# A change to a kernel

A Trainium2 kernel in Tile. Each change is traced through the code before it is run; then its result is given, and at the end why.

## The inputs

From the reference program:

~~~python
D_MODEL = 1024
BATCH = 1
SEQ = 256
DEPTH = 1
N_MEM = 256
EPS = 1e-6
S5_WIDTH = D_MODEL // 2
S5_GROUP = 16
S5_GROUPS = S5_WIDTH // S5_GROUP
S5_STATE = 64
DT_MIN = 1e-3
DT_MAX = 1e-1
M_WIDTH = D_MODEL // 2
M_HEADS = 4
M_HEAD_DIM = M_WIDTH // M_HEADS
M_CONV = 4
M_CHUNK = 128
X_HEADS = 4
X_HEAD_DIM = D_MODEL // X_HEADS
D_FF = ((8 * D_MODEL // 3 + 255) // 256) * 256
FFN_CONV = 3
IN_WIDTHS = (S5_WIDTH, M_WIDTH, M_WIDTH, M_WIDTH, M_WIDTH, M_HEADS, M_HEADS, 2 * D_MODEL)
IN_WIDTH = sum(IN_WIDTHS)
DEPTH_2 = 2
Q_BLOCK = 128
LN_EPS = 1e-5
RMS_EPS = 1e-5
N_BUCKETS = 32
MAX_DISTANCE = 2048
N_BIAS_COLS = 16
A_HEADS = 4
A_QK = 64
A_V = 128
B_PAIRS = ((128, 1), (512, 4), (2048, 16))
B_HEADS = 4
B_DIM = 64
C_HEADS = 8
C_KV_GROUPS = 2
C_DIM = 64
CMP_LEN = 32
CMP_STRIDE = 16
CMP_HIDDEN = 256
SLC_BLOCK = 64
SLC_TOP_N = 16
SLC_Q_CHUNK = 32
WIN_SIZE = 512
D_HEADS = 8
D_Q_LORA = 384
D_KV_LORA = 256
D_NOPE = 64
D_ROPE = 32
D_V = 64
ROPE_THETA = 10000.0
CONV_W = 3
def setup_inputs(seed=0):
    out = dict(first_inputs(seed))
    for name, value in second_inputs(seed + 1).items():
        if name != "x":
            out[name + "_2"] = value
    return out
def setup_inputs(seed=0):
    import zlib
    import numpy as np
    out = dict(_drawn_inputs(seed))
    spreads = {}
    factors = {'s5_lam_re': 64.0,
     's5_lam_im': 41.72,
     's5_b_re': 60.504,
     's5_b_im': 59.528,
     's5_c_re': 58.384,
     's5_c_im': 59.496,
     's5_log_dt': 43.184,
     's5_b_glu': 8.0,
     'm_conv_b': 8.0,
     'm_b_i': 8.0,
     'm_norm_g': 4.997,
     'b_gate': 8.0,
     'x_norm_g': 8.0,
     'mem_norm_g': 8.0,
     'f_norm_g': 3.629,
     'f_conv_b': 7.372,
     'ev_lambda_2': 3.395,
     'ev_subln_2': 8.0,
     'od_cmp_pe_2': 8.0,
     'od_q_norm_2': 8.0,
     'od_kv_norm_2': 8.0,
     'ffn_conv_b_2': 8.0}
    for name, (base, spread) in spreads.items():
        noise = np.random.default_rng([zlib.crc32(name.encode()), seed]).standard_normal(out[name].shape)
        drawn = base * np.exp(spread * noise) if base else spread * noise
        out[name] = jnp.asarray(drawn.astype(out[name].dtype))
    for name, factor in factors.items():
        out[name] = (out[name] * factor).astype(out[name].dtype)
    return out
~~~

## The kernel

This version passes the check below. Parts that the changes do not touch are left out, as marked.

~~~python
import itertools
import math
from contextlib import ExitStack
import numpy as np
import concourse.bacc as bacc
import concourse.bass as bass
import concourse.tile as tile
from concourse import mybir
from concourse.bass_utils import run_bass_kernel_spmd
F32 = mybir.dt.float32
F32R = mybir.dt.float32r
AF = mybir.ActivationFunctionType
ALU = mybir.AluOpType
AX = mybir.AxisListType
PSUM = bass.MemoryType.PSUM
DRAM = bass.MemoryType.DRAM
P = 128
S = 256
D = 1024
NEG = -1.0e30
E32 = float(np.float32(math.e))
ECOR = math.e / E32 - 1.0
DFF = 2816
NFF = DFF // P
ALPHA = 4.0 ** 0.25
LAM_INIT = 0.8 - 0.6 * math.exp(-0.3 * 0)
MAGIC = 12582912.0
WPRI = 300
NRAW = 7
NRMS = 12
ORDER = ("kv0 ks w0 q w1 c0 tm c1 ckv kr CS0 CS1 CO0 kn CS2 CO1 CS3 CO2 kd CO3 cq uk uv uq DS0 DS1 DO0 DS2 DO1 DS3 "
         "DO2 DO3").split()
EORDER = ("aq av keep AS0 AS1 AO0 AO1 bq0 bq1 bq2 BS0 bv1 BS1 an bv0 bv2 BO0 BO1").split()
RA = 4
RG = 3
NROD = 7
WXB = 2
LPRI = 600
def bucket(dist):
    n = np.maximum(dist, 0)
    nf = np.maximum(n, 1).astype(np.float32)
    large = 16 + (np.log(nf / np.float32(16)) / np.float32(math.log(2048 / 16)) * np.float32(16)).astype(np.int32)
    return np.where(n < 16, n, np.minimum(large, 31))
def column_orders():
# ... lines 45 to 72 left out
    o["ev_fm"], o["ev_tm"] = fm, tm
    up = []
    for n in range(NFF):
        up += r(n * 128, 128) + r(DFF + n * 128, 128)
    o["ff_up"] = up
    return o
def chunked(w, C, cols=None, rows=None):
    w = np.asarray(w)
    if rows is not None:
        w = w[rows]
    if cols is not None:
        w = w[:, cols]
    K, N = w.shape
    kt = K // P
    return np.ascontiguousarray(
        w.reshape(kt, P, N // C, C).transpose(2, 1, 0, 3).reshape(N // C, P, kt * C))
def fcol(v):
    v = np.asarray(v).reshape(-1)
    return np.ascontiguousarray(v.reshape(-1, P).T)
def fcols(m):
    m = np.asarray(m)
    t, n = m.shape
    return np.ascontiguousarray(m.reshape(t, n // P, P).transpose(2, 1, 0).reshape(P, -1))
class Pack:
    def __init__(self):
        self.parts, self.off, self.n = [], {}, 0
    def add(self, name, arr):
        arr = np.asarray(arr)
        full = np.zeros((P, arr.shape[1]), np.float32)
        full[: arr.shape[0]] = arr
        self.off[name] = (self.n, arr.shape[1])
        self.n += arr.shape[1]
        self.parts.append(full)
    def array(self):
        return np.ascontiguousarray(np.concatenate(self.parts, axis=1))
def host_arrays(i):
    g = {k: np.asarray(v) for k, v in i.items()}
    o = column_orders()
    A = {}
# ... lines 112 to 155 left out
    pk.add("m_bif", np.tile(np.concatenate([g["m_b_i"][0], g["m_b_f"][0]])[None], (P, 1)))
# ... lines 157 to 167 left out
    pk.add("lam", np.tile(g["ev_lambda_2"].reshape(1, 256), (P, 1)))
# ... lines 169 to 176 left out
    ps = Pack()
# ... lines 178 to 192 left out
    one = np.ones((64, S), np.float32)
# ... lines 194 to 219 left out
    for h in range(4):
        for p in range(3):
            sel[1 + p, 8 + h * 3 + p] = 1.0
            tcols.append(4 + 4 * p + h)
    A["btab"] = np.ascontiguousarray(np.concatenate(
        [np.concatenate([g["rel_bias_2"][:, tcols], sel], axis=0), oh], axis=1))
    return A, (pk.off, ps.off, po.off, pe_.off)
def program(tc, nc, a, offs, dump=lambda n, t: None):
    with ExitStack() as ctx:
        _program(ctx, tc, nc, a, offs, dump)
def _program(ctx, tc, nc, a, offs, dump):
    V, ACT, G, PE = nc.vector, nc.scalar, nc.gpsimd, nc.tensor
    off_c, off_s, off_o, off_e = offs
    pool = lambda st, name, bufs, **k: st.enter_context(tc.tile_pool(name=name, bufs=bufs, **k))
# ... lines 234 to 246 left out
    def T(pl, shape, tag, dt=F32, **k):
        cnt[0] += 1
        return pl.tile(list(shape), dt, tag=tag, name="%s_%d" % (tag, cnt[0]), **k)
    mult, add, sub = ALU.mult, ALU.add, ALU.subtract
    stt = V.scalar_tensor_tensor
    tt = V.tensor_tensor
# ... lines 253 to 257 left out
    C = {k: consts[:, o:o + n] for k, (o, n) in off_c.items()}
# ... lines 259 to 264 left out
    G.memset(zero, 0.0)
    ebase = T(cp, [P, 16], "ebase")
    G.memset(ebase, E32)
    def bc(ap, shape):
        return ap.to_broadcast(list(shape))
    def pexp(x, shape, tag):
        n = shape[-1]
        assert len(shape) == 2
        r = T(sm, shape, tag)
        G.tensor_tensor(r, ebase[:shape[0], :n], x, op=ALU.pow)
        c = T(sm, shape, tag + "c")
        ts(c, x, ECOR, 1.0, op0=mult, op1=add)
        tt(r, r, c, op=mult)
        return r
    def wload(name, i, c0=0, c1=None):
        src = a[name][i]
        src = src[:, c0:src.shape[-1] if c1 is None else c1]
        n = src.shape[-1]
        with tc.high_priority(WPRI):
            raw = T(wr, [P, n], "raw")
            nc.sync.dma_start(raw, src)
            hi, lo = [T(next(wp[s]), [P, n], s, F32R) for s in ("hi", "lo")]
            ACT.copy(hi, raw)
            tt(lo, raw, hi, op=sub)
        return hi, lo
    def fm_mm(ps, w, kt, cw, c0, xh, xl, start=True, stop=True, skip=False):
        hi, lo = w
        for k in range(kt):
            o = k * cw + c0
            mm(ps, hi[:, o:o + P], xh[:, k, :], start=start and k == 0, stop=False, skip_group_check=skip)
            mm(ps, hi[:, o:o + P], xl[:, k, :], start=False, stop=False, skip_group_check=skip)
            mm(ps, lo[:, o:o + P], xh[:, k, :], start=False, stop=stop and k == kt - 1, skip_group_check=skip)
    def tm_mm(ps, w, ks, cw, tok, xh, xl, start=True, stop=True, skip=False):
        hi, lo = w
        t = slice(tok * P, tok * P + P)
        for j, k in enumerate(ks):
            wsl = slice(j * cw, (j + 1) * cw)
            mm(ps, xh[:, k, t], hi[:, wsl], start=start and j == 0, stop=False, skip_group_check=skip)
            mm(ps, xh[:, k, t], lo[:, wsl], start=False, stop=False, skip_group_check=skip)
            mm(ps, xl[:, k, t], hi[:, wsl], start=False, stop=stop and j == len(ks) - 1, skip_group_check=skip)
    class Two:
        def __init__(self, *tiles):
            self.tiles = tiles
        def __getitem__(self, ix):
            return self.tiles[ix[1]][ix[0], ix[2]]
    def gemm_pairs(name, pairs, kt, xh, xl, evac, cw=P, single=None, raw=None, join=False, ahead=None, ring=None,
                   joint=None):
        for j, pr in enumerate(pairs):
            early_ = 0 if raw is None else min(2, raw["tiles"])
            apart = early_ == 1 or (single is not None and j == len(pairs) - 1)
            if early_ == 2:
                rps = raw["banks"](2)
                for n in range(2):
                    fm_mm(rps[n], wload(name, 2 * pr + n), kt, P, 0, raw["h"], raw["l"])
                evac(j, raw["fix"](rps))
                continue
            pl_, tag_ = next(ring) if ring and not apart else (pg, "g")
            ps = T(pl_, [P, 2, S], tag_) if not apart else None
            for n in range(2):
                nt = 2 * pr + n
                per = cw // P
                if n < early_:
                    rps = raw["banks"](1)
                    fm_mm(rps[0], wload(name, nt), kt, P, 0, raw["h"], raw["l"])
                    continue
                if nt % per == 0:
                    segs = [(k, min(8, kt - k)) for k in range(0, kt, 8)]
                    if ahead:
                        segs, ws = ahead.pop(0)
                    else:
                        ws = [wload(name, nt // per, k * cw, (k + m) * cw) for k, m in segs]
                if early_:
                    pn = T(pa, [P, S], "a")
                else:
                    pn = T(pg, [P, S], "g") if apart else ps[:, n, :]
                for (k, m), w in zip(segs, ws):
                    fm_mm(pn, w, m, cw, (nt % per) * P, xh[:, k:], xl[:, k:],
                          start=k == 0 and (apart or not join or n == 0), stop=k + m == kt, skip=join)
                if apart and not early_:
                    single(nt, pn)
            if early_:
                evac(j, Two(raw["fix"](rps)[:, 0, :], pn))
            elif not apart:
                evac(j, ps)
    def fm_joint(ps, w, ks, X, first, last):
        hi, lo = w
        f2 = ps.rearrange("p a s -> p (a s)")
        for j, k in enumerate(ks):
            o = slice(j * P, j * P + P)
            mm(f2, hi[:, o], X[:, k].rearrange("p a s -> p (a s)"), start=first and j == 0, stop=False,
               skip_group_check=True)
            mm(ps[:, 0, :], lo[:, o], X[:, k, 0, :], start=False, stop=last and j == len(ks) - 1,
               skip_group_check=True)
    def gemm_joint(name, kt, X, joint, single, ring):
        xh, xl = X[:, :, 0, :], X[:, :, 1, :]
        for nt in range(8):
            segs = [range(k, min(k + 8, kt)) for k in range(0, kt, 8)]
            if nt == 7:
                pn = T(pg, [P, S], "g")
            else:
                pl_, tag_ = next(ring)
                pn = T(pl_, [P, 2, S], tag_)
            for ks in segs:
                w = wload(name, nt, ks[0] * P, (ks[-1] + 1) * P)
                if nt == 7:
                    fm_mm(pn, w, len(ks), P, 0, xh[:, ks[0]:], xl[:, ks[0]:], start=ks[0] == 0, stop=ks[-1] + 1 == kt)
                else:
                    fm_joint(pn, w, ks, X, ks[0] == 0, ks[-1] + 1 == kt)
            (single if nt == 7 else joint)(nt, pn)
    def gemm32(name, pairs, kt, x32, evac, cw=256):
        for j, pr in enumerate(pairs):
            ps = T(pg, [P, 2, S], "g")
            with tc.high_priority(WPRI):
                raw = T(wr, [P, kt * cw], "raw")
                nc.sync.dma_start(raw, a[name][pr])
            for n in range(2):
                for k in range(kt):
                    o = k * cw + n * P
                    mm(ps[:, n, :], raw[:, o:o + P], x32[:, k, :], start=k == 0, stop=k == kt - 1)
            evac(j, ps)
    def gemm_tm(name, ch, xh, xl, evac, cw=256):
        for j, c in enumerate(ch):
            if cw == 256:
# ... lines 388 to 392 left out
            for k0 in range(0, 8, step):
                k1 = min(8, k0 + step)
                w = wload(name, c, cw * k0, cw * k1)
                for t in range(2):
                    tm_mm(pt[t], w, range(k0, k1), cw, t, xh, xl,
                          start=k0 == 0 and (t == 0 or cw > 256), stop=k1 == 8, skip=cw == 256)
            evac(j, ps if cw == 256 else pt)
    def col_sums(st, groups):
        total = sum(len(lst) for lst in groups)
        seen = 0
        todo = [list(g) for g in groups]
        while any(todo):
            for c, lst in enumerate(todo):
                if not lst:
                    continue
                p = lst.pop(0)
                seen += 1
                for b in range(2):
                    mm(st[:, 2 * c + b:2 * c + b + 1], p[:, b * P:(b + 1) * P], ones[:, 0:1],
                       start=seen == 1 and b == 0, stop=seen == total and b == 1, skip_group_check=True)
    def pair_sums(pieces, st, col):
        for b in range(2):
            lst = [(p, n) for p, w in pieces for n in range(w)]
            for k, (p, n) in enumerate(lst):
                mm(st[:, col + b:col + b + 1], p[:, n, b * P:(b + 1) * P], ones[:, 0:1],
                   start=k == 0, stop=k == len(lst) - 1)
    def tiles(x, kt):
        n = kt - 2 if kt > 4 else 0
        out = [x[:, k:k + 2, :] for k in range(0, n, 2)]
        return out, [x[:, k, :] for k in range(n, kt)]
    def folded(pairs, singles):
        if not pairs:
            return list(singles)
        acc = T(tp, [P, 2, S], "sqa", bufs=2)
        G.tensor_tensor(acc, pairs[0], pairs[1], op=add)
        for p in pairs[2:]:
            tt(acc, acc, p, op=add)
        one = acc[:, 0, :]
        tt(one, one, acc[:, 1, :], op=add)
        for p in singles[:-1]:
            tt(one, one, p, op=add)
        return [one, singles[-1]]
    def squares(x, kt):
        pairs, singles = tiles(x, kt)
        o1, o2 = [], []
        for p in pairs:
            sq = T(tp, [P, 2, S], "sq", bufs=3)
            act(sq, p, AF.Square)
            o1.append(sq)
        for p in singles:
            sq = T(tp, [P, S], "sq1", bufs=2)
            act(sq, p, AF.Square)
            o2.append(sq)
        return o1, o2
    def row_bcast(cols, at=None):
        rb = T(*(at or (pm,)), [P, len(cols) * P], "g" if at else "m")
        for j, c in enumerate(cols):
            mm(rb[:, j * P:(j + 1) * P], bc(c, [P, P]), ident, start=True, stop=True)
        return rb
    def rstd_cols(st, n, d, eps, tag):
        ms = T(sm, [P, n], tag + "ms")
        act(ms, st, AF.Copy, scale=1.0 / d, bias=eps)
        r = T(sm, [P, n], tag + "r")
        G.tensor_tensor(r, ms, mhalf[:, :n], op=ALU.pow)
        return r
    def rms_cols(x, kt, eps, at=None):
        st = T(*(at or (pm,)), [P, 2], "g" if at else "m")
        col_sums(st, [folded(*squares(x, kt))])
        return rstd_cols(st, 2, kt * P, eps, "rms")
    def split(src, h, l, scale=None):
        if scale is None:
            ACT.copy(h, src)
            tt(l, src, h, op=sub)
        else:
            act(h, src, AF.Copy, scale=scale)
            stt(l, src, scale, h, op0=mult, op1=sub)
    def half(v, tag):
        h = T(cp, list(v.shape), tag)
        ts(h, v, 0.5, None, op0=mult)
        return h
    def raw_scaled(x, g, b, n):
        uh, ul = T(hp, [P, 8, n], "xh", F32R), T(hp, [P, 8, n], "xl", F32R)
        with tc.high_priority(LPRI):
            for c, v in zip(range(S, n), (g, b)):
                split(v, uh[:, :, c], ul[:, :, c])
            for k in range(8):
                act(uh[:, k, 0:S], x[:, k, :], AF.Copy, scale=g[:, k:k + 1])
                stt(ul[:, k, 0:S], x[:, k, :], g[:, k:k + 1], uh[:, k, 0:S], op0=mult, op1=sub)
        return dict(h=uh, l=ul, n=n)
    def rms_split(x, kt, g, eps, h, l, pl):
        with tc.high_priority(LPRI):
            r = rms_cols(x, kt, eps)
        raw = raw_scaled(x, g, None, S)
        with tc.high_priority(LPRI):
            rb = row_bcast([r[:, 0:1], r[:, 1:2]])
            rs = T(tp, [P, S], "rs")
            ACT.copy(rs, rb)
            for k in range(kt):
                t = T(tp, [P, S], "sq", bufs=3)
                stt(t, x[:, k, :], g[:, k:k + 1], rs, op0=mult, op1=mult)
                split(t, h[:, k, :], l[:, k, :])
        places = iter([(pa, "a")] * 4 + [(pg, "g")] * 3)
        def banks(n):
            raw["tiles"] -= n
            pl_, tag = next(places)
            ps = T(pl_, [P, 2, S], tag)
            return [ps[:, j, :] for j in range(n)]
        def fix(rps):
            f = T(pl, [P, 2, S], "fx", bufs=2)
            for n in range(2):
                tt(f[:, n, :], rps[n], rs, op=mult)
            return f
        raw.update(fix=fix, banks=banks, tiles=NRMS)
        return raw
    def rms_defer(x, kt, g, eps, h, l, at=None):
        for k in range(kt):
            act(h[:, k, :], x[:, k, :], AF.Copy, scale=g[:, k:k + 1])
            stt(l[:, k, :], x[:, k, :], g[:, k:k + 1], h[:, k, :], op0=mult, op1=sub)
        r = rms_cols(x, kt, eps, at)
        rb = row_bcast([r[:, 0:1], r[:, 1:2]], at)
        rs = T(tp, [P, S], "rs")
        ACT.copy(rs, rb)
        return rs, r
    def back(v):
        return v.rearrange("p (t s) -> p t s", t=2)[:, :, ::-1]
    def halves(v):
        return v.rearrange("p (t s) -> p t s", t=2)
    def back2(v):
        return v.rearrange("p a (t s) -> p a t s", t=2)[:, :, :, ::-1]
    def halves2(v):
        return v.rearrange("p a (t s) -> p a t s", t=2)
    def bc2(rs):
        return bc(rs[:, None, :], [P, 2, S])
    def act_split():
        return T(hp, [P, 8, S], "xh", F32R), T(hp, [P, 8, S], "xl", F32R)
    def ffn(norm, up, dn, cw, cb, both, evac):
        with tc.tile_pool(name="ff%d" % cnt[0], bufs=1) as fp:
            h, l = T(fp, [P, 8, S], "nh", F32R), T(fp, [P, 8, S], "nl", F32R)
            raw = norm(h, l, fp)
            mx = T(fp, [P, NFF, 2, S], "mx", F32R)
            mh, ml = mx[:, :, 0, :], mx[:, :, 1, :]
            def conv(ps, col):
                y = T(fp, [P, S], "cv", bufs=4)
                act(y, ps, AF.Identity, bias=cb[:, col:col + 1], scale=cw[:, 3 * col + 2:3 * col + 3])
                stt(y[:, 1:], ps[:, :S - 1], cw[:, 3 * col + 1:3 * col + 2], y[:, 1:], op0=mult, op1=add)
                stt(y[:, 2:], ps[:, :S - 2], cw[:, 3 * col:3 * col + 1], y[:, 2:], op0=mult, op1=add)
                return y
            def ev(n, ps):
                if both:
                    ya = conv(ps[:, 0, :], n)
                    yb = conv(ps[:, 1, :], NFF + n)
                    ge = T(fp, [P, S], "ge", bufs=2)
                    act(ge, ya, AF.Gelu_apprx_tanh)
                    tt(ge, ge, yb, op=mult)
                else:
                    yb = conv(ps[:, 1, :], n)
                    ge = T(fp, [P, S], "ge", bufs=2)
                    act(ge, yb, AF.Gelu_apprx_tanh)
                    tt(ge, ge, ps[:, 0, :], op=mult)
                split(ge, mh[:, n, :], ml[:, n, :])
            ring = itertools.cycle([(pa, "a")] * RA + [(pg, "g")] * RG) if RA else None
            gemm_pairs(up, range(NFF), 8, h, l, ev, raw=raw, ring=ring)
            gemm_joint(dn, NFF, mx, evac["joint"], evac["single"], ring)
    def residual(x, xn):
        def ev(j, ps):
            tt(xn[:, 2 * j:2 * j + 2, :], ps, x[:, 2 * j:2 * j + 2, :], op=add)
        def single(n, ps):
            with tc.high_priority(LPRI):
                tt(xn[:, n, :], ps, x[:, n, :], op=add)
        def joint(n, ps):
            tt(xn[:, n, :], ps[:, 0, :], x[:, n, :], op=add)
            tt(xn[:, n, :], ps[:, 1, :], xn[:, n, :], op=add)
        return dict(evac=ev, single=single, joint=joint)
    def s5_prep(bp):
        t16 = lambda tag, n=16: T(bp, [P, n], tag)
        lr, li, ldt = C["lr"], C["li"], C["ldt"]
        dt = pexp(ldt, [P, 16], "s5dt")
        xr, th = t16("xr"), t16("th")
        tt(xr, lr, dt, op=mult)
        tt(th, li, dt, op=mult)
        er = pexp(xr, [P, 16], "s5er")
        def rnd(out, x, scale):
            ts(out, x, scale, MAGIC, op0=mult, op1=add)
            ts(out, out, MAGIC, None, op0=sub)
        n, r = t16("n"), t16("r")
        rnd(n, th, 2.0 / math.pi)
        stt(r, n, -1.5703125, th, op0=mult, op1=add)
        stt(r, n, -4.837512969970703125e-4, r, op0=mult, op1=add)
        stt(r, n, -7.549789948768648e-8, r, op0=mult, op1=add)
        z, sn, cn, w = t16("z"), t16("sn"), t16("cn"), t16("w")
        tt(z, r, r, op=mult)
        ts(sn, z, -1.9515295891e-4, 8.3321608736e-3, op0=mult, op1=add)
        tt(sn, sn, z, op=mult)
        stt(sn, sn, -1.6666654611e-1, z, op0=add, op1=mult)
        stt(sn, sn, 1.0, r, op0=mult, op1=mult)
        tt(sn, sn, r, op=add)
        ts(cn, z, 2.443315711809948e-5, -1.388731625493765e-3, op0=mult, op1=add)
        tt(cn, cn, z, op=mult)
        stt(cn, cn, 4.166664568298827e-2, z, op0=add, op1=mult)
        tt(cn, cn, z, op=mult)
        stt(cn, z, -0.5, cn, op0=mult, op1=add)
        ts(cn, cn, 1.0, None, op0=add)
        j, cq, sq = t16("j"), t16("cq"), t16("sq")
        rnd(j, n, 0.25)
        stt(j, j, -4.0, n, op0=mult, op1=add)
        stt(w, j, -1.0, j, op0=mult, op1=ALU.max)
        ts(cq, w, -1.0, 1.0, op0=mult, op1=add)
        ts(sq, w, -1.0, 2.0, op0=mult, op1=add)
        tt(sq, sq, j, op=mult)
        pr = T(bp, [P, 16, 5], "pr")
        pi = T(bp, [P, 16, 5], "pi")
        G.memset(pr[:, :, 0:1], 1.0)
        G.memset(pi[:, :, 0:1], 0.0)
        ar, ai = pr[:, :, 1], pi[:, :, 1]
        def cmul(orr, oi, xr_, xi_, yr, yi):
            n_ = len(orr.shape) > 2 and orr.shape[2] or 1
            sh = list(orr.shape)
            t = [T(bp, sh, "cm%d_%d" % (n_, q_), bufs=2) for q_ in range(4)]
            tt(t[0], xr_, yr, op=mult)
            tt(t[1], xi_, yi, op=mult)
            tt(t[2], xr_, yi, op=mult)
            tt(t[3], xi_, yr, op=mult)
            tt(orr, t[0], t[1], op=sub)
            tt(oi, t[2], t[3], op=add)
        cs_, sn_ = t16("cs_"), t16("sn_")
        cmul(cs_, sn_, cn, sn, cq, sq)
        tt(ar, er, cs_, op=mult)
        tt(ai, er, sn_, op=mult)
        den, a1 = t16("den"), t16("a1")
        tt(den, lr, lr, op=mult)
        tt(z, li, li, op=mult)
        tt(den, den, z, op=add)
        V.reciprocal(den, den)
        nli = t16("nli")
        ts(nli, li, -1.0, None, op0=mult)
        cmul(pr[:, :, 2], pi[:, :, 2], ar, ai, ar, ai)
        sq2 = lambda X: bc(X[:, :, 2:3], [P, 16, 2])
        ts(a1, ar, -1.0, None, op0=add)
# ... lines 631 to 635 left out
        cmul(cr[:, :, 2], ci[:, :, 2], cr[:, :, 3], ci[:, :, 3], ar, ai)
        cmul(cr[:, :, 0:2], ci[:, :, 0:2], cr[:, :, 2:4], ci[:, :, 2:4], sq2(pr), sq2(pi))
        cmul(pr[:, :, 3:5], pi[:, :, 3:5], pr[:, :, 1:3], pi[:, :, 1:3], sq2(pr), sq2(pi))
        NL = 5
        akr, aki, akn = T(bp, [P, NL, 16], "akr"), T(bp, [P, NL, 16], "aki"), T(bp, [P, NL, 16], "akn")
        V.tensor_copy(akr[:, 0, :], pr[:, :, 4])
        V.tensor_copy(aki[:, 0, :], pi[:, :, 4])
        for k in range(1, NL):
            cmul(akr[:, k, :], aki[:, k, :], akr[:, k - 1, :], aki[:, k - 1, :], akr[:, k - 1, :], aki[:, k - 1, :])
        ts(akn, aki, -1.0, None, op0=mult)
        return cr, ci, pr, pi, akr, aki, akn
    def s5(bp, b2, K5, U, prep):
        cr, ci, pr, pi, akr, aki, akn = prep
        NL = 5
        CR = T(bp, [P, 16, 5, 2, 16], "CR")
        CN = T(bp, [P, 16, 5, 2, 16], "CN")
        KS = T(bp, [P, 16, P], "KS")
        VR = T(bp, [P, 16, P], "gs")
        VI = T(bp, [P, 16, P], "gm")
# ... lines 655 to 661 left out
        b_re, b_im, c_re, c_im = g16("b_re"), g16("b_im"), g16("c_re"), g16("c_im")
        def outer(eng, xa, ya, xb, yb, nt, tag):
            sh = [P, 4, nt, 16]
            m = []
            for x_, y_ in ((xa, ya), (xb, yb)):
                t = T(bp, sh, tag + str(len(m)))
                eng.tensor_tensor(t, bc(x_[:, :, :, None], sh), bc(y_[:, :, None, :], sh), op=mult)
                m.append(t)
            return m
        halves = [(g, slice(64 * g, 64 * g + 64)) for g in range(2)]
        for b in range(4):
            s4 = slice(4 * b, 4 * b + 4)
            BR, BI = bt[b % 2][:, 0], bt[b % 2][:, 1]
            crb, cib, brb, bib = cr[:, s4, :], ci[:, s4, :], b_re[:, s4, :], b_im[:, s4, :]
            prb, pib, xrb, xib = pr[:, s4, :], pi[:, s4, :], c_re[:, s4, :], c_im[:, s4, :]
            m = outer(V, crb, brb, cib, bib, 4, "mb")
            for g, hs in halves:
# ... lines 679 to 688 left out
            for src, dst in ((BR, VR), (BI, VI)):
                tr = T(pa, [P, 4, P], "a")
                for q in range(4):
                    PE.transpose(tr[:, q, :], src[:, q].rearrange("p t g h -> p (t g h)"), ident)
                ACT.copy(dst[:, s4, :], tr)
            kp = T(pa, [32, 4, P], "a")
            for q in range(4):
# ... lines 696 to 700 left out
            for t in range(4):
                ACT.copy(KS[32 * t:32 * t + 32, s4, 32 * t:], kp[:, :, :P - 32 * t])
        us = T(dr, [16, 32, 4, 64], "us")
        U2 = T(bp, [P, 16, 64], "U2")
# ... lines 705 to 707 left out
        ST = T(bp, [P, 2, 16, 65], "ST")
        V.memset(ST[:, :, :, 0:1], 0.0)
        for b in range(4):
            vp = T(pa, [P, 2, 4, 64], "a")
            for r_, W in enumerate((VR, VI)):
                for q in range(4):
                    mm(vp[:, r_, q, :], W[:, 4 * b + q, :], U2[:, 4 * b + q, :], start=True, stop=True)
            ACT.copy(ST[:, :, 4 * b:4 * b + 4, 1:], vp)
        def combine(k, d0, n_):
            d = 1 << k
# ... lines 718 to 736 left out
        for b in range(2):
            yp = T(pa, [P, 2, 4, 64], "a")
            for k in range(2 * b, 2 * b + 2):
# ... lines 740 to 748 left out
                Y = Y4[:, k]
# ... lines 750 to 753 left out
    def s5_glu(bp, b2, y):
        yx = T(bp, [P, 2, 4, S], "KS", F32R)
        ysh, ysl = yx[:, 0], yx[:, 1]
        bgl = half(C["b_glu"], "bglu")
        def ev(j_, ps):
            s2 = slice(2 * j_, 2 * j_ + 2)
            sg = T(b2, [P, 2, S], "msg", bufs=1)
            for q in range(2):
                act(sg[:, q], ps[:, q, :], AF.Tanh, bias=bgl[:, 2 * j_ + q:2 * j_ + q + 1], scale=0.5)
            stt(sg, sg, 1.0, y[:, s2, :], op0=add, op1=mult)
            split(sg, ysh[:, s2, :], ysl[:, s2, :], 0.5)
        gemm32("w_glu", range(2), 4, y, ev)
        return ysh, ysl
    def mlstm(bp, b2, K5, ifs, qk, vm, og):
# ... lines 768 to 776 left out
        tt(s_, s_, z, op=mult)
        tt(q_, s_, s_, op=mult)
# ... lines 779 to 792 left out
        tt(w, ig, bcum, op=sub)
# ... lines 794 to 800 left out
        M = T(bp, [4, 2, P], "M")
# ... lines 802 to 855 left out
    def transpose_out(src_blocks, pl=None, tag="a"):
        tr = T(pl or pa, [P, 4, P], tag)
        for k, b in enumerate(src_blocks):
            PE.transpose(tr[:, k, :], b, ident)
        return tr
    def cross(ap_, x1):
# ... lines 862 to 864 left out
        ms_, mc_ = rms_defer(mem, 8, C["mem_norm_g"], 1e-6, memh, meml)
        kh, kl = [T(ap_, [P, 8, S], "k" + s, F32R) for s in "hl"]
        vh, vl = [T(ap_, [P, 2, D], "v" + s, F32R) for s in "hl"]
        def scaled(ps, rs, h, l):
            t = T(tp, [P, 2, S], "sq", bufs=3)
            tt(t, ps, bc2(rs), op=mult)
            split(t, h, l)
        def ev_k(j, ps):
            s2 = slice(2 * j, 2 * j + 2)
            scaled(ps, ms_, kh[:, s2, :], kl[:, s2, :])
        def ev_v(j, ps):
            for t in range(2):
                c = slice(j * 256, (j + 1) * 256)
                split(ps[:, t, :], vh[:, t, c], vl[:, t, c], mc_[:, t:t + 1])
        gemm_pairs("x_wk", range(4), 8, memh, meml, ev_k)
        gemm_tm("x_wv", range(4), memh, meml, ev_v)
        xh, xl = act_split()
        rs, _ = rms_defer(x1, 8, C["x_norm_g"], 1e-6, xh, xl)
        qh, ql = [T(ap_, [P, 8, S], "q" + s, F32R) for s in "hl"]
        oh, ol = T(ap_, [P, 8, S], "oh", F32R), T(ap_, [P, 8, S], "ol", F32R)
        def x_scores(h, ps):
# ... lines 886 to 905 left out
        def x_out(h, p):
            tr = transpose_out([p[:, t, m * P:(m + 1) * P] for m in range(2) for t in range(2)])
            pT = T(ap_, [P, 2, 2, S], "xpT", F32R, bufs=2)
            split(tr.rearrange("p (m t) b -> p m (t b)", m=2), pT[:, 0], pT[:, 1])
            o = T(pm, [P, 2, S], "m")
            for d in range(2):
                for m in range(2):
                    c = slice(h * 256 + d * P, h * 256 + (d + 1) * P)
                    mm(o[:, d, :], vh[:, m, c], pT[:, 0, m, :], start=m == 0, stop=False)
                    mm(o[:, d, :], vh[:, m, c], pT[:, 1, m, :], start=False, stop=False)
                    mm(o[:, d, :], vl[:, m, c], pT[:, 0, m, :], start=False, stop=m == 1)
            split(o, oh[:, 2 * h:2 * h + 2, :], ol[:, 2 * h:2 * h + 2, :])
        held = []
        def ev(h, ps):
            held.append((h, x_scores(h, ps)))
            if h >= 1:
                x_out(*held.pop(0))
        gemm_pairs("x_wq", range(4), 8, xh, xl, ev)
        x_out(*held.pop(0))
        x2 = T(xp, [P, 8, S], "x")
        gemm_pairs("x_wo", range(4), 8, oh, ol, **residual(x1, x2))
        return x2
    def ln_stats(z):
        with tc.high_priority(LPRI):
            st = T(pm, [P, 4], "m")
            col_sums(st, [folded(*tiles(z, 8)), folded(*squares(z, 8))])
        return st
    def ln_rstd(st):
        nmu, mq = T(sm, [P, 2], "lnmu"), T(sm, [P, 2], "lnmq")
        act(nmu, st[:, 0:2], AF.Copy, scale=-1.0 / D)
        act(mq, st[:, 2:4], AF.Copy, scale=1.0 / D, bias=1e-5)
        var = T(sm, [P, 2], "lnv")
        G.tensor_tensor(var, nmu, nmu, op=mult)
        G.tensor_tensor(var, mq, var, op=sub)
        r = T(sm, [P, 2], "lnr")
        G.tensor_tensor(r, var, mhalf[:, :2], op=ALU.pow)
        return nmu, r
    def layer_norm(z, g, b, h, l, xn, pl, tr_="lnrow", tf="fx"):
        st = ln_stats(z)
        raw = raw_scaled(z, g, b, S + 2)
        with tc.high_priority(LPRI):
# ... lines 947 to 950 left out
            rs = T(pl, [P, 2, S], tr_)
            ACT.copy(rs.rearrange("p a s -> p (a s)"), rb)
            rr, rn = rs[:, 0], rs[:, 1]
            for k, w in ((0, 1), (1, 1), (2, 2), (4, 2), (6, 2)):
# ... lines 955 to 963 left out
        places = iter([(pa, "a")] * 4 + [(pg, "g")] * 3)
        def banks(n):
            raw["tiles"] -= n
            return [T(pl_, [P, raw["n"]], tag) for pl_, tag in (next(places) for _ in range(n))]
        def fix(rps):
            f = T(pl, [P, 2, S], tf, bufs=2)
            for n in range(len(rps)):
                wgb = T(sm, [P, 2], "wgb")
                V.tensor_copy(wgb, rps[n][:, S:S + 2])
                act(f[:, n, :], rn, AF.Identity, scale=wgb[:, 0:1], bias=wgb[:, 1:2])
                t = T(tp, [P, S], "sq", bufs=3)
                tt(t, rps[n][:, 0:S], rr, op=mult)
                tt(f[:, n, :], f[:, n, :], t, op=add)
            return f
        raw.update(fix=fix, banks=banks, tiles=NRAW if tf == "fx" else NROD)
        return raw
    def last_norm(z):
# ... lines 981 to 986 left out
        def turn(k):
            for t in range(2):
                PE.transpose(zt[t][k // 4][:, (k % 4) * P:(k % 4 + 1) * P], z[:, k, t * P:(t + 1) * P], ident)
# ... lines 990 to 1003 left out
    def residual_a(x, zt):
        def ev(j, ps):
            s2 = slice(2 * j, 2 * j + 2)
            stt(zt[:, s2, :], x[:, s2, :], ALPHA, ps, op0=mult, op1=add)
        def single(n, ps):
            with tc.high_priority(LPRI):
                stt(zt[:, n, :], x[:, n, :], ALPHA, ps, op0=mult, op1=add)
        def joint(n, ps):
            stt(zt[:, n, :], x[:, n, :], ALPHA, ps[:, 0, :], op0=mult, op1=add)
            tt(zt[:, n, :], ps[:, 1, :], zt[:, n, :], op=add)
        return dict(evac=ev, single=single, joint=joint)
    def biased(out, ps, bias, scale, low, init=3e38):
        V.tensor_tensor_reduce(out, ps, bias, -scale, init, add, ALU.min, low)
    def pv(o, v0, v1, pT):
        mm(o, v0, pT[:, 0:S], start=True, stop=False)
        mm(o[:, P:S], v1, pT[:, S:S + P], start=False, stop=True)
    def pv_pair(o, heads, first, last):
        for r, (v0, v1, pT) in enumerate(heads):
            mm(o[64 * r:64 * r + 64, :], v0, pT[:, 0:S], start=first, stop=False, skip_group_check=True)
        for r, (v0, v1, pT) in enumerate(heads):
            mm(o[64 * r:64 * r + 64, P:S], v1, pT[:, S:S + P], start=False, stop=last, skip_group_check=True)
    def attention(steps, kind, count, score, out):
        held = {}
        for n in range(count):
            def first(n=n):
                held[n] = score(n)
            def second(n=n):
                out(n, held.pop(n))
            steps["%sS%d" % (kind, n)] = first
            steps["%sO%d" % (kind, n)] = second
    def even(ap_, xh, xl, W, rs, rc, keep):
        q = T(ap_, [P, 4, S], "eq")
        k = T(ap_, [P, 4, S], "ek")
        va = T(ap_, [P, 2, 512], "eva")
        yh, yl = T(ap_, [P, 6, S], "eyh", F32R), T(ap_, [P, 6, S], "eyl", F32R)
        oa_ = []
# ... lines 1040 to 1047 left out
        def evq(j, ps):
            s2 = slice(2 * (j % 2), 2 * (j % 2) + 2)
            if j < 2:
                tt(back2(q[:, s2, :]), halves2(ps), halves2(bc2(rs)), op=mult)
            else:
                tt(k[:, s2, :], ps, bc2(rs), op=mult)
        def evva(j, ps):
            for t in range(2):
                act(va[:, t, j * 256:(j + 1) * 256], ps[:, t, :], AF.Copy, scale=rc[:, t:t + 1])
        def a_scores(h2):
            wts = T(ap_, [P, 2, 3 * P], "ew", bufs=2)
# ... lines 1059 to 1082 left out
        def a_out(h2, wts):
            o = T(pm, [P, 2, S], "m")
            for hh in range(2):
                tr = transpose_out([wts[:, hh, j * P:(j + 1) * P] for j in range(3)])
                pT = T(ap_, [P, 3 * P], "epT", bufs=3)
                ACT.copy(pT, tr[:, 0:3].rearrange("p a b -> p (a b)"))
                hv = slice((2 * h2 + hh) * P, (2 * h2 + hh) * P + P)
                pv(o[:, hh, :], va[:, 0, hv], va[:, 1, hv], pT)
            if not oa_:
                oa_.append(T(ap_, [P, 4, S], "ek"))
            V.tensor_copy(halves2(oa_[0][:, 2 * h2:2 * h2 + 2, :]), back2(o))
        def a_norm():
# ... lines 1095 to 1112 left out
        def evb(i, dst, order):
            def f(j, ps):
                tt(order(dst[:, 2 * i:2 * i + 2, :]), halves2(ps), halves2(bc2(rs)), op=mult)
            return f
        def evvb(i):
            def f(j, ps):
                for t in range(2):
                    act(vb[:, i, t, :], ps[:, t, :], AF.Copy, scale=rc[:, t:t + 1])
            return f
        def b_qk(i):
            gemm_pairs("ev_fm", [4 + 2 * i], 8, xh, xl, evb(i, qb, back2))
            gemm_pairs("ev_fm", [5 + 2 * i], 8, xh, xl, evb(i, kb, halves2))
        def b_scores(h2):
            pb = []
            for t in range(2):
# ... lines 1128 to 1150 left out
                for hh in range(2):
                    ts(sb[:, hh], sb[:, hh], den[:, hh:hh + 1], None, op0=mult)
                pb.append(sb)
            return pb
        def b_out(h2, pb):
            o = T(pm, [P, S], "m")
            for i in range(3):
                pT = []
                for hh in range(2):
                    tr = transpose_out([pb[0][:, hh, i, :], pb[1][:, hh, i, 0:P], pb[1][:, hh, i, P:S]])
                    pT.append(T(ap_, [P, 3 * P], "epT", bufs=3))
                    ACT.copy(pT[hh], tr[:, 0:3].rearrange("p a b -> p (a b)"))
                hv = [slice((2 * h2 + hh) * 64, (2 * h2 + hh) * 64 + 64) for hh in range(2)]
                pv_pair(o, [(vb[:, i, 0, hv[hh]], vb[:, i, 1, hv[hh]], pT[hh]) for hh in range(2)], i == 0, i == 2)
            split(back(o), halves(yh[:, 4 + h2, :]), halves(yl[:, 4 + h2, :]))
        steps = dict(aq=lambda: gemm_pairs("ev_fm", range(4), 8, xh, xl, evq),
                     av=lambda: gemm_tm("ev_tm", range(2), xh, xl, evva), keep=keep, an=a_norm)
        for i in range(3):
# ... lines 1169 to 1175 left out
    def odd(ap_, xh, xl, W, KO, raw):
        X2 = T(ap_, [P, 2, 2, S], "s4")
        X = [X2[:, j] for j in range(2)]
        KH = [T(ap_, [P, 2, S], "okh%d" % g, F32R) for g in range(2)]
        KL = [T(ap_, [P, 2, S], tag, F32R) for tag in ("oks", "ocx")]
        grp = (slice(0, 64), slice(64, 128))
        for g in range(2):
            ACT.copy(KL[g][grp[1 - g]], bc(zero[grp[1 - g], None, :], [64, 2, S]))
        out = []
        def heads():
            if not out:
                out.extend(T(ap_, [P, 8, S], tag, F32R) for tag in ("oyh", "oyl"))
            return out
        def evc(j, ps):
            if j == 1:
                for g in range(2):
                    for r in range(2):
                        ACT.copy(KH[g][grp[r]], ps[grp[g]])
                    tt(KL[g][grp[g]], ps[grp[g]], KH[g][grp[g]], op=sub)
                return
            for u in range(2):
                V.tensor_copy(X[u][0:64, 0, :], ps[0:64, u, :])
                ACT.copy(X[u][64:128, 0, 0:S - 1], ps[0:64, u, 1:S])
                V.tensor_copy(X[u][0:64, 1, :], ps[64:128, u, :])
                ACT.copy(X[u][64:128, 1, 0:S - 1], ps[64:128, u, 1:S])
# ... lines 1201 to 1203 left out
        def kv0():
            gemm_pairs("od_fm", [0], 8, xh, xl, evc, raw=raw)
            for u in range(2):
              xe = T(ap_, [P, 16, 2, 16], "ow1", bufs=2)
              xes.append(xe)
              G.memset(xe, 0.0)
              for half in range(2):
                  src = X[u][:, :, 16 * half:16 * half + 240].rearrange("p g (c l) -> p l g c", l=16)[:, 0:16:2]
                  tt(xe[:, 8 * half:8 * half + 8, :, 0:15], src,
                     bc(pe[:, u, 8 * half:8 * half + 8][:, :, None, None], [P, 8, 2, 15]), op=add)
# ... lines 1214 to 1216 left out
        def evv(j, pt):
            gn = T(ap_, [P, 2, 24], "ogn")
            for t in range(2):
                ACT.copy(vs[:, t, :], pt[t][:, 0:256])
                act(gn[:, t, :], pt[t][:, 256:280], AF.Exp, scale=-1.0)
            ts(gn, gn, 1.0, None, op0=add)
            V.reciprocal(gn, gn)
            gp = T(pm, [P, 48], "m")
            mm(gp, KO["flip"], gn.rearrange("p t c -> p (t c)"), start=True, stop=True)
            V.tensor_copy(gt.rearrange("p t c -> p (t c)"), gp)
        def evqr(j, ps):
            for n in range(2):
                ACT.copy(back(late["q"][:, 2 * j + n, :]), halves(ps[:, n, :]))
            s2 = slice(2 * j, 2 * j + 2)
            for g in range(2):
                src, QS = late["q"][grp[g], s2, :], late["QS"][g]
                ACT.copy(QS[grp[g], s2, :], src)
                tt(QS[grp[1 - g], s2, :], src, QS[grp[g], s2, :], op=sub)
        def qproj():
            late["q"] = T(ap_, [P, 4, S], "s4")
            QS = T(hp, [P, 2, 4, S], "xh", F32R)
            late["QS"] = [QS[:, g] for g in range(2)]
            gemm_pairs("od_fm", [3, 4], 8, xh, xl, evqr, raw=raw)
        def ksproj():
            gemm_pairs("od_fm", [1], 8, xh, xl, lambda j, ps: evc(1, ps), raw=raw)
        kcb = T(ap_, [P, 2, 16], "okc")
        G.memset(kcb, 0.0)
        VB = T(ap_, [P, 8, 64], "ovb")
        w1s = [[], []]
        def cmp_w(u):
            n = 4 * 256
            with tc.high_priority(WPRI):
                if u == 0:
                    t2 = T(ap_, [P, 2 * n], "oyh")
                    w1s[u] += [T(ap_, [P, n], "csb1", bufs=2) for _ in range(2)] + [t2[:, :n], t2[:, n:]]
                else:
                    t2 = T(ap_, [P, 2 * n], "oyl")
                    w1s[u] += [t2[:, :n], t2[:, n:], T(wr, [P, n], "raw"), T(wr, [P, n], "raw")]
                for qr in range(4):
                    nc.sync.dma_start(w1s[u][qr], a["cmp_w1"][4 * u + qr])
# ... lines 1257 to 1294 left out
        def tmproj():
            gemm_tm("od_tm", [0], xh, xl, evv, cw=280)
# ... lines 1297 to 1331 left out
        def c_scores(i):
            QS = late["QS"]
# ... lines 1334 to 1377 left out
        def evk(j, ps):
            ACT.copy(late["ckv"], ps)
        def ckvproj():
            late["ckv"] = T(ap_, [P, 2, S], "ockv")
            gemm_pairs("od_fm", [2], 8, xh, xl, evk)
        def ckvnorm():
            ckx, ckv = T(hp, [P, 2, 2, S], "xl", F32R), late["ckv"]
            late["ckx"] = ckx
            late["k"] = rms_defer(ckv, 2, C["kv_norm"], 1e-5, ckx[:, 0], ckx[:, 1], (pg,))
        def cqproj():
            cqb = T(ap_, [P, 2, 3, S], "ocx", F32R)
            late["cqx"] = cqx = [cqb[:, n] for n in range(2)]
            for n in range(3):
                ps = T(pg, [P, S], "g")
                fm_mm(ps, wload("od_fm", 10 + n), 8, P, 0, xh, xl)
                ACT.copy(cq[:, n, :], ps)
            qrs, _ = rms_defer(cq, 3, C["q_norm"], 1e-5, cqx[0], cqx[1], (pg,))
            te = late["te"] = T(ap_, [P, 2, S], "oks")
            tt(te, KO["teo"].rearrange("p (a s) -> p a s", a=2), bc2(qrs), op=mult)
        def krproj():
            ps = T(pg, [P, S], "g")
            fm_mm(ps, wload("od_fm", 13), 8, P, 0, xh, xl)
            t = T(tp, [P, S], "sq", bufs=3)
            kr = late["kr"] = T(ap_, [P, S], "okr")
            tt(kr[0:64], ps[64:128], KO["ts"][64:128], op=mult)
            tt(t[0:64], ps[0:64], KO["tc"][0:64], op=mult)
            tt(kr[0:64], kr[0:64], t[0:64], op=add)
        def kdcopy():
            kr, KD = late["kr"], T(hp, [P, 8, S], "xh")
            late["KD"] = KD
            for par in range(2):
                rr = slice(64, 128) if par == 0 else slice(0, 64)
                V.tensor_copy(KD[rr, par:8:2, :], bc(kr[0:64, None, :], [64, 4, S]))
        def evuk(j, ps):
            KD, krs = late["KD"], late["k"][0]
            for n in range(2):
                c = 2 * j + n
                tt(KD[0:64, 2 * c, :], ps[0:64, n, :], krs[0:64], op=mult)
                tt(KD[64:128, 2 * c + 1, :], ps[64:128, n, :], krs[64:128], op=mult)
        def ukproj():
            ckx = late["ckx"]
            gemm_pairs("od_uk", range(2), 2, ckx[:, 0], ckx[:, 1], evuk, cw=512)
        def uvproj():
            ckx, krc = late["ckx"], late["k"][1]
            vd = late["vd"] = T(ap_, [P, 2, 512], "s4")
            wv = wload("od_uv", 0)
            for t in range(2):
                ps = T(pg, [P, 512], "g")
                tm_mm(ps, wv, range(2), 512, t, ckx[:, 0], ckx[:, 1])
                act(vd[:, t, :], ps, AF.Copy, scale=krc[:, t:t + 1])
        def evuq(j, ps):
            tt(late["QD"][:, 2 * j:2 * j + 2, :], ps, late["te"], op=mult)
        def uqproj():
            late["QD"] = T(hp, [P, 8, S], "xl")
            gemm_pairs("od_uq", range(4), 3, *late["cqx"], evuq, cw=256)
        blk = ((0, slice(0, P)), (1, slice(P, 3 * P)))
        def d_scores(h2):
            KD, QD = late["KD"], late["QD"]
# ... lines 1436 to 1452 left out
        def d_out(h2, sb):
            vd = late["vd"]
            o = T(pm, [P, S], "m")
            pT = []
            for hh in range(2):
                tr = transpose_out([sb[:, hh, j * P:(j + 1) * P] for j in range(3)])
                pT.append(T(ap_, [P, 3 * P], "epT", bufs=3))
                ACT.copy(pT[hh], tr[:, 0:3].rearrange("p a b -> p (a b)"))
            hv = [slice((2 * h2 + hh) * 64, (2 * h2 + hh) * 64 + 64) for hh in range(2)]
            pv_pair(o, [(vd[:, 0, hv[hh]], vd[:, 1, hv[hh]], pT[hh]) for hh in range(2)], True, True)
            yh, yl = heads()
            split(o, yh[:, 4 + h2, :], yl[:, 4 + h2, :])
# ... lines 1465 to 1471 left out
    with ExitStack() as ph:
# ... lines 1473 to 1494 left out
        U = T(bp, [P, 4, 4, 64], "U")
        def ev_u(j, ps):
            for n in range(2):
                tt(U[:, 2 * j + n], ps[:, n, :].rearrange("p (c t) -> p t c", t=4),
                   rs.rearrange("p (c t) -> p t c", t=4), op=mult)
# ... lines 1500 to 1521 left out
        def ev_vif(j, pt):
            for t in range(2):
                act(vm[:, t, 0:2, 0:128], pt[t][:, 0:256].rearrange("p (h d) -> p h d", h=2), AF.Copy,
                    scale=rc[:, t:t + 1])
                stt(ifs[:, t, :], pt[t][:, 256:264], rc[:, t:t + 1], C["m_bif"], op0=mult, op1=add)
        def ev_vm(j, ps):
            for t in range(2):
                act(vm[:, t, 2:4, 0:128], ps[:, t, :].rearrange("p (h d) -> p h d", h=2), AF.Copy,
                    scale=rc[:, t:t + 1])
        rch = half(rc, "rch")
        bgt = half(C["b_gate"], "bgt")
        def ev_o(j, ps):
            for t in range(2):
                o = og[:, t, j * 256:(j + 1) * 256]
                act(o, ps[:, t, :], AF.Tanh, scale=rch[:, t:t + 1])
                ts(o, o, 0.5, 0.5, op0=mult, op1=add)
# ... lines 1538 to 1543 left out
        def ev_g(j, ps):
            dst = gs if j < 4 else gm
            gp = T(b2, [P, 2, S], "mcv")
            tt(gp, ps, bc2(rs), op=mult)
            for n in range(2):
                act(dst[:, (2 * j + n) % 8, :], gp[:, n, :], AF.Tanh, bias=bgt[:, 2 * j + n:2 * j + n + 1],
                    scale=0.5)
        gemm_pairs("w_fm", range(6, 14), 8, xh, xl, ev_g)
        ysh, ysl = s5_glu(bp, b2, y5)
        def ev_bs(j, ps):
            s2 = slice(2 * j, 2 * j + 2)
            stt(gs[:, s2, :], gs[:, s2, :], 1.0, ps, op0=add, op1=mult)
        gemm_pairs("w_brs", range(4), 4, ysh, ysl, ev_bs, cw=256)
        mgh, mgl = act_split()
        def ev_bm(j, ps):
            s2 = slice(2 * j, 2 * j + 2)
            stt(gm[:, s2, :], gm[:, s2, :], 1.0, ps, op0=add, op1=mult)
            tt(gm[:, s2, :], gm[:, s2, :], gs[:, s2, :], op=add)
            split(gm[:, s2, :], mgh[:, s2, :], mgl[:, s2, :], 0.5)
# ... lines 1563 to 1578 left out
    def keep():
        for k in range(8):
            stt(xa[:, k, :], x3[:, k, :], C["final_norm_g"][:, k:k + 1], rs, op0=mult, op1=mult)
    vec = T(dr, [20, 384], "vec")
    def hankel(h0, n):
        return bass.AP(vec.tensor, vec.offset + 384 * h0, [[1, P], [384, n], [1, S]])
    with ExitStack() as ph:
# ... lines 1586 to 1593 left out
        W = T(ap_, [P, 16, S], "W")
# ... lines 1595 to 1599 left out
    for i in range(2):
        def norm(j, zt, xn):
            g, b = C["ln_g%d%d" % (i, j)], C["ln_b%d%d" % (i, j)]
            return lambda h, l, pl, *tags: layer_norm(zt, g, b, h, l, xn, pl, *tags)
        if i == 1:
            with ExitStack() as ph:
# ... lines 1606 to 1608 left out
                KO = {k: cod[:, o:o + n] for k, (o, n) in off_o.items()}
                W = T(ap_, [P, 8, S], "W")
# ... lines 1611 to 1626 left out
def kernel(**inputs):
    arrays, offs = host_arrays(inputs)
    nc = bacc.Bacc("TRN2", target_bir_lowering=False, num_devices=1)
    a = {k: nc.dram_tensor(k, v.shape, F32, kind="ExternalInput").ap() for k, v in arrays.items()}
    a["out"] = nc.dram_tensor("out", (S, D), F32, kind="ExternalOutput").ap()
    with tile.TileContext(nc, schedule_with_timeline_sim=True) as tc:
        program(tc, nc, a, offs)
    r = run_bass_kernel_spmd(nc, [arrays], core_ids=[0])
    o = np.asarray(r.results[0]["out"])
    return o.reshape(1, S, D)
~~~

## The check

Each version is built for the chip and then run in the instruction-level simulator with its race detector on. The run must end, and the outputs must be finite and agree with the reference within bounds. A version can fail by a data race, a semaphore race, a deadlock, NaN or inf, wrong values, a read of memory that it has not written, or a refusal by the build. The simulator fills memory that was never written with NaN and refuses most reads of bytes that still belong to an earlier tile. Tile gives a tile its slot at its first write; tiles of one tag take their slots in the order in which the code first writes them, while other ready work may be reordered; a deadlock over slots is found when the kernel is built.

## Change 1, to the kernel above

~~~diff
--- before.py
+++ after.py
@@ -307,8 +307,13 @@
             self.tiles = tiles
         def __getitem__(self, ix):
             return self.tiles[ix[1]][ix[0], ix[2]]
+    class Sum(Two):
+        def total(self, n, out):
+            ACT.copy(out, self.tiles[n][:, 1, :])
+            tt(out, self.tiles[n][:, 0, :], out, op=add)
+            return out
     def gemm_pairs(name, pairs, kt, xh, xl, evac, cw=P, single=None, raw=None, join=False, ahead=None, ring=None,
-                   joint=None):
+                   joint=None, wide=None):
         for j, pr in enumerate(pairs):
             early_ = 0 if raw is None else min(2, raw["tiles"])
             apart = early_ == 1 or (single is not None and j == len(pairs) - 1)
@@ -317,6 +322,14 @@
                 for n in range(2):
                     fm_mm(rps[n], wload(name, 2 * pr + n), kt, P, 0, raw["h"], raw["l"])
                 evac(j, raw["fix"](rps))
+                continue
+            if wide is not None and not early_:
+                banks = []
+                for n in range(2):
+                    pl_, tag_ = next(ring)
+                    banks.append(T(pl_, [P, 2, S], tag_))
+                    fm_joint(banks[n], wload(name, 2 * pr + n), range(kt), wide, True, True)
+                evac(j, Sum(*banks))
                 continue
             pl_, tag_ = next(ring) if ring and not apart else (pg, "g")
             ps = T(pl_, [P, 2, S], tag_) if not apart else None
@@ -527,7 +540,8 @@
         return T(hp, [P, 8, S], "xh", F32R), T(hp, [P, 8, S], "xl", F32R)
     def ffn(norm, up, dn, cw, cb, both, evac):
         with tc.tile_pool(name="ff%d" % cnt[0], bufs=1) as fp:
-            h, l = T(fp, [P, 8, S], "nh", F32R), T(fp, [P, 8, S], "nl", F32R)
+            hl = T(fp, [P, 8, 2, S], "nhl", F32R)
+            h, l = hl[:, :, 0, :], hl[:, :, 1, :]
             raw = norm(h, l, fp)
             mx = T(fp, [P, NFF, 2, S], "mx", F32R)
             mh, ml = mx[:, :, 0, :], mx[:, :, 1, :]
@@ -545,13 +559,15 @@
                     act(ge, ya, AF.Gelu_apprx_tanh)
                     tt(ge, ge, yb, op=mult)
                 else:
-                    yb = conv(ps[:, 1, :], n)
+                    wide = isinstance(ps, Sum)
+                    yb = conv(ps.total(1, T(fp, [P, S], "sg", bufs=2)) if wide else ps[:, 1, :], n)
+                    va = ps.total(0, T(fp, [P, S], "sv", bufs=2)) if wide else ps[:, 0, :]
                     ge = T(fp, [P, S], "ge", bufs=2)
                     act(ge, yb, AF.Gelu_apprx_tanh)
-                    tt(ge, ge, ps[:, 0, :], op=mult)
+                    tt(ge, ge, va, op=mult)
                 split(ge, mh[:, n, :], ml[:, n, :])
             ring = itertools.cycle([(pa, "a")] * RA + [(pg, "g")] * RG) if RA else None
-            gemm_pairs(up, range(NFF), 8, h, l, ev, raw=raw, ring=ring)
+            gemm_pairs(up, range(NFF), 8, h, l, ev, raw=raw, ring=ring, wide=None if both else hl)
             gemm_joint(dn, NFF, mx, evac["joint"], evac["single"], ring)
     def residual(x, xn):
         def ev(j, ps):
~~~

### Trace

1. The diff, hunk by hunk.
- Hunk 1 adds `class Sum(Two)` with `total`. It is one ACT read of the `[:, 1, :]` half of a PSUM tile into `out`, then a VectorE add of the `[:, 0, :]` half. It also adds the argument `wide=None` to `gemm_pairs`.
- Hunk 2 adds a branch that takes two ring banks per pair, tags `a`/`g`, and fills each with `fm_joint`.
- Hunk 3 merges tags `nh` and `nl` into one `nhl` tile [P, 8, 2, S]; `h` and `l` become strided views.
- Hunk 4, in `ev`'s `else` arm, adds `fp` tags `sg` and `sv`, [P, S], bufs=2. It also passes `wide=None if both else hl`.

2. Python names and types. `total` uses `ACT` and `tt`, both locals of `_program`. A method of a class defined there closes over them. Inside `ev`, `wide` is assigned in the `else` arm and read only there. `isinstance(ps, Sum)` is false for a plain `Two` and for the tile returned by `fix`, so those keep `ps[:, 1, :]`. `Sum(*banks)` inherits `__init__(*tiles)`, so `self.tiles[n]` is a [P, 2, S] tile. No name is missing.

3. Which pairs take the branch? With `raw["tiles"]` = NRAW = 7, pairs 0, 1, 2 have `early_` = 2 and end in the earlier `continue`; the count falls 7, 5, 3, 1. Pair 3 has `early_` = 1, so `not early_` is false. It takes the old route: `banks(1)`, `T(pa, [P, S], "a")`, `fm_mm` with `xh[:, k:]`, `Two(...)`. Pair 4 has 0 left and goes wide, and so do pairs 5 to 21. With NRMS = 12, pairs 0 to 5 are early. `next(ring)` is called only with a ring; RA = 4 makes `ring` a real cycle. The only caller passing `wide` passes `ring` too.

4. Are the weights the same block? The old path at cw = P has `per` = 1, `segs` = [(0, 8)], and `wload(name, nt, 0, 1024)`. The new one is `wload(name, 2 * pr + n)`, with `c1` None giving the full width. A chunk is kt*C = 8*128 = 1024 columns, so it is the same block. `fm_joint` uses `o = j*P`: 0:128 at j = 0, 512:640 at j = 4, 896:1024 at j = 7. The indices agree.

5. Matmul shapes and results. `X[:, k]` of `hl` is [P, 2, S], contiguous 512 elements, and the rearrangement gives [P, 512]. `f2` is [P, 512] fp32 = 2048 bytes, exactly one bank. The Trainium skill's PSUM page puts the limit of one matmul output at one 2 KiB bank, so this is legal. Half 0 gets hi·h plus lo·h, and half 1 gets hi·l. `total` adds the halves: hi·h + hi·l + lo·h, the same three terms as `fm_mm`. The order of sums differs only in fp32 rounding.

6. Accumulation bits. `wide, True, True` becomes `first=True, last=True`. At j = 0 the first matmul has start=True and writes all 512 columns, so it clears the bank and then sets every column's bit. The lo matmul at j = 0 has start=False and adds on columns 0:256. At j = 1..7 both have start=False and add. Could half 1 lose its partial sum? No later start lands in that bank before the evacuation, because each `n` has its own tile. Half 1's last matmul carries stop=False, but the group check is skipped on both calls, and by the same skill page `last_mm` has no observable effect. Closed by `skip_group_check=True` and one bank per `n`.

7. `total` on the engines. `ACT.copy(out, tiles[n][:, 1, :])` reads PSUM fp32 and writes SBUF fp32. `tt(out, tiles[n][:, 0, :], out)` has one PSUM and one SBUF input, within VectorE's limit of one PSUM tensor input. In place on `out`: same address and step, elementwise, so each element is read before it is replaced. Do ACT and VectorE read one bank at once? The add reads `out`, which ACT wrote, so a tracked dependency makes it wait for the copy. For `n` = 1 then `n` = 0 the banks differ, and each bank sees copy then add. The matmuls into the bank precede both through the tile dependency, and the next tenant waits for the slot release.

8. `conv` on an SBUF input. `act(y, ps, ...)` takes the `sg` tile. The two `stt` calls read `ps[:, :S - 1]` and `ps[:, :S - 2]` from SBUF with `y` in SBUF, all 128 partitions starting at 0, so both VectorE inputs share quadrant 0. Every column of `sg` was written by both `total` instructions. `va` is read once, by `tt(ge, ge, va)`, also from partition 0. No unwritten byte is read.

9. Slots of the ring. After the raw phase the cycle starts at `a`: pair 4 takes a, a; pair 5 a, a; pair 6 g, g; pair 7 g, a; pair 21 continues likewise. A pair needs two banks before its evacuation. The worst case for one tag is two, while RA = 4 and RG = 3 entries are cycled; the pool's `bufs` lies in left-out lines, but `places` takes four `a` and three `g` tiles in the raw phase. Each tile's readers are its own `total`, which wait on nothing later. Could a tile wait on its own successor? Tiles are first written in code order (bank n = 0, bank n = 1, then evacuation, then the next pair), so the waits always point backwards. `gemm_joint` then draws from the same iterator, one tile per `nt`, and `nt` = 7 takes a `g` outside it, again released by an earlier reader. No cycle appears.

10. `sg` and `sv` with bufs=2. Pair 6's `sg` waits for pair 4's `conv` readers, which depend on pair 4's sum. Pair 6's `sv` waits for pair 4's product, which needs `ge` of pair 4, whose slot needs the `split` of an earlier pair. All of these point backwards.

11. The merged tile. `rms_split` writes `h[:, k, :]` and `l[:, k, :]` for k = 0..7, so each (k, 0 or 1) block of 256 is filled. `layer_norm`'s writes to `h` and `l` are left out; a slice of `hl[:, :, 0, :]` behaves as a slice of `mh`, already used for `mx`. Its reader at pair 3, `xh[:, 0:]` then `[:, k, :]`, gives a unit-step [P, 256] row. The matmul dtype stays F32R. A rearrangement that merges k and s inside the unseen lines would be refused, but nothing printed shows one.

12. Space. `nh` + `nl` = 2 × 8192 = 16384 bytes, and `nhl` = 8·2·256·4 = 16384. `sg` and `sv` add 2·2·1024 = 4096 bytes per partition, in the `both` false case only. The surrounding pools are left out, so the total cannot be formed. This remains an open build risk.

13. Weighing. No printed line gives a fault. The riskiest new access is the pair of reads of one PSUM bank by ACT and VectorE in `total`; it closes by `tt(out, self.tiles[n][:, 0, :], out, op=add)` depending on the copy's output. The remaining doubt is 4 KiB of SBUF and the unseen writes in `layer_norm`. The forecast is that the version passes.

Verdict before the run: it passes the check (chance of passing: 84 in 100).

### Result

The version passed the check. It also gave the right result on a Trainium2 chip.

## Why change 1 passed

A near version was refused by the build:

~~~text
AssertionError: tensor_tensor: in0 and in1 cannot both be in PSUM; an instruction reads at most one non-scalar input from PSUM (copy one to SBUF first)
  line 569, in ffn: gemm_pairs(up, range(NFF), 8, h, l, ev, raw=raw, ring=ring, wide=None if both else hl)
  line 331, in gemm_pairs: evac(j, Sum(*banks))
  line 562, in ev: yb = conv(ps.total(1, T(fp, [P, S], "sg", bufs=2)) if wide else ps[:, 1, :], n)
  line 312, in total: tt(out, self.tiles[n][:, 0, :], self.tiles[n][:, 1, :], op=add)
~~~

From that version to this one:

~~~diff
--- before.py
+++ after.py
@@ -310,5 +310,6 @@
     class Sum(Two):
         def total(self, n, out):
-            tt(out, self.tiles[n][:, 0, :], self.tiles[n][:, 1, :], op=add)
+            ACT.copy(out, self.tiles[n][:, 1, :])
+            tt(out, self.tiles[n][:, 0, :], out, op=add)
             return out
     def gemm_pairs(name, pairs, kt, xh, xl, evac, cw=P, single=None, raw=None, join=False, ahead=None, ring=None,
~~~

The sum of a wide bank's two halves could most easily have broken. `fm_joint` leaves hi·h plus lo·h in `[:, 0, :]` and hi·l in `[:, 1, :]` of one PSUM tile, so a direct add has both tensor inputs in PSUM. The near version did that with `tt(out, self.tiles[n][:, 0, :], self.tiles[n][:, 1, :], op=add)`, and the build refused it: "in0 and in1 cannot both be in PSUM".

Here `ACT.copy(out, self.tiles[n][:, 1, :])` first puts one half in the `sg` or `sv` tile. Then `tt(out, self.tiles[n][:, 0, :], out, op=add)` has one PSUM input and one SBUF input. The add reads what the copy wrote, which also keeps ScalarE and VectorE from being in that bank together.

The deciding rule is in the message. The Trainium skill's PSUM page gives the chip's side: of two PSUM inputs, the second reads as zeros with no error. What the near version would do on a chip is not run.

The values hold because each `n` has its own bank. Its single start matmul at j = 0 covers all 512 columns, so every later matmul into either half accumulates.

The trace in hindsight. The forecast was right. Step 7 decided it: it counted "one PSUM and one SBUF input" and derived the order of copy and add from `out`. Step 6 closed the accumulation. The counts hold on recount: tiles left 7, 5, 3, 1; pairs 4 to 21 wide; ring draws a, a / a, a / g, g / g, a; 512 fp32 = 2048 bytes; 4096 bytes for `sg` and `sv`. Step 9 rested on pool `bufs` in left-out lines, step 11 on the unseen writes of `layer_norm`, and step 12 on pools not printed. The pass settles these for this build: space sufficed, no slot deadlock was found, and the strided `h` and `l` views were accepted.

To carry over. When a change sums two parts of a matmul result that both lie in PSUM, count the tensor inputs each VectorE instruction takes from PSUM: at most one. If a copy moves the other part to SBUF, check that the add reads the copy's output, since that orders the two engines on the bank.
